# A change to a kernel

A Trainium2 kernel in raw Bass. Each change is traced through the code before it is run; then its result is given, and at the end why.

## The inputs

From the reference program:

~~~python
D_MODEL = 1024
BATCH = 1
SEQ = 512
DEPTH = 1
CHUNK = 64
N_META = 16
D_CONV = D_MODEL // 4
CONV_WIDTH = 31
N_Q_HEADS = 8
N_KV_HEADS = 2
HEAD_DIM = 64
D_ATTN = N_Q_HEADS * HEAD_DIM
D_KV = N_KV_HEADS * HEAD_DIM
WINDOW = 128
N_PREV_CHUNKS = WINDOW // CHUNK - 1
N_HGRN_HEADS = 4
HGRN_DIM = 64
D_HGRN = N_HGRN_HEADS * HGRN_DIM
D_MIX = D_CONV + D_ATTN + D_HGRN
IN_SPLITS = (2 * D_CONV, D_ATTN, D_KV, D_KV, D_HGRN, D_HGRN, D_HGRN, D_HGRN)
D_IN_PROJ = 2 * D_CONV + D_ATTN + 2 * D_KV + 4 * D_HGRN
N_GROUPS = 4
EXPERTS_PER_GROUP = 8
N_EXPERTS = N_GROUPS * EXPERTS_PER_GROUP
TOP_K = 2
D_EXPERT = D_MODEL // 4
EPS = 1e-6
kernel_name = "hymba_chunked_conv_swa_hgrn2_hmoe"
_drawn_inputs = setup_inputs
def setup_inputs(seed: int = 0) -> dict:
    key = jax.random.key(seed)
    ks = jax.random.split(key, 24)
    def n(k, shape, scale):
        return scale * jax.random.normal(k, shape, jnp.float32)
    return {
        "x": n(ks[0], (BATCH, SEQ, D_MODEL), 1.0),
        "meta_tokens": n(ks[1], (N_META, D_MODEL), 1.0),
        "mix_norm": 1.0 + n(ks[2], (DEPTH, D_MODEL), 0.02),
        "w_in": n(ks[3], (DEPTH, D_MODEL, D_IN_PROJ), D_MODEL ** -0.5),
        "conv_dw_w": n(ks[4], (DEPTH, CONV_WIDTH, D_CONV), CONV_WIDTH ** -0.5),
        "conv_dw_b": n(ks[5], (DEPTH, D_CONV), 0.02),
        "conv_ln_g": 1.0 + n(ks[6], (DEPTH, D_CONV), 0.02),
        "conv_ln_b": n(ks[7], (DEPTH, D_CONV), 0.02),
        "attn_sinks": n(ks[8], (DEPTH, N_Q_HEADS), 0.5),
        "hgrn_lb_logits": n(ks[9], (DEPTH, D_HGRN), 0.5),
        "hgrn_norm_g": 1.0 + n(ks[10], (DEPTH, D_HGRN), 0.02),
        "w_out": n(ks[11], (DEPTH, D_MIX, D_MODEL), D_MIX ** -0.5),
        "ffn_norm": 1.0 + n(ks[12], (DEPTH, D_MODEL), 0.02),
        "w_router_group": n(ks[13], (DEPTH, D_MODEL, N_GROUPS), D_MODEL ** -0.5),
        "b_router_group": n(ks[14], (DEPTH, N_GROUPS), 0.01),
        "w_router_expert": n(ks[15], (DEPTH, D_MODEL, N_EXPERTS), D_MODEL ** -0.5),
        "b_router_expert": n(ks[16], (DEPTH, N_EXPERTS), 0.01),
        "w_exp_gate": n(ks[17], (DEPTH, N_EXPERTS, D_MODEL, D_EXPERT), D_MODEL ** -0.5),
        "w_exp_up": n(ks[18], (DEPTH, N_EXPERTS, D_MODEL, D_EXPERT), D_MODEL ** -0.5),
        "w_exp_down": n(ks[19], (DEPTH, N_EXPERTS, D_EXPERT, D_MODEL), D_EXPERT ** -0.5),
        "final_norm": 1.0 + n(ks[20], (D_MODEL,), 0.02),
    }
def setup_inputs(seed=0):
    import zlib
    import numpy as np
    out = dict(_drawn_inputs(seed))
    spreads = {}
    factors = {'conv_ln_g': 9.369,
     'conv_ln_b': 3.949,
     'attn_sinks': 15.319,
     'hgrn_norm_g': 11.845,
     'b_router_group': 11.442,
     'b_router_expert': 12.745,
     'final_norm': 8.67,
     'ffn_norm': 2.673}
    for name, (base, spread) in spreads.items():
        noise = np.random.default_rng([zlib.crc32(name.encode()), seed]).standard_normal(out[name].shape)
        drawn = base * np.exp(spread * noise) if base else spread * noise
        out[name] = __import__('jax').numpy.asarray(drawn.astype(out[name].dtype))
    for name, factor in factors.items():
        out[name] = (out[name] * factor).astype(out[name].dtype)
    return out
~~~

## The kernel

This version passes the check below. Parts that the changes do not touch are left out, as marked.

~~~python
import numpy as np
import concourse.bass as bass
from concourse import mybir
from collections import namedtuple
from contextlib import ExitStack
F32 = mybir.dt.float32
I32 = mybir.dt.int32
U32 = mybir.dt.uint32
ALU = mybir.AluOpType
ACT = mybir.ActivationFunctionType
AX = mybir.AxisListType.X
P = 128
D = 1024
KT = D // P
SEQ = 512
NT = SEQ // P
META = 16
# ... lines 18 to 42 left out
def rows_plan():
    first = [("early", c, [(2 * c + n, ROWS_A * n, ROWS_A) for n in range(2)]) for c in range(EARLY)]
    rest = [("late" if c else "picked", AT_REST + c, [(p, ROWS_B * n, ROWS_B) for n, p in enumerate(ps)]) for c, ps in enumerate(REST)]
    heavy = [("late", p - RING, [(p, 0, 64), (p, 64, 64)]) for p in range(RING, AT_MID)]
    mixed = [("late", HEAVY + m, [(p, 0, 64), (AT_LIGHT + m, 64, 32)] + ([(AT_LIGHT2 + m, 96, 32)] if AT_LIGHT2 + m < NE else []))
             for m, p in enumerate([SLOTS, *range(AT_MID, AT_LIGHT)])]
    plan = [first[0], rest[0], first[1], rest[1], first[2]]
    for i, m in enumerate(mixed):
# ... lines 51 to 62 left out
for _i, (_, _, _blocks) in enumerate(PLAN):
    for _n, (_p, _row, _size) in enumerate(_blocks):
        BLOCKS.append(Block(USE.index(_p), _i, _size, _row, _n == 0, _n + 1 == len(_blocks)))
LAST_OF = [max(n for n, k in enumerate(BLOCKS) if k.s == s) for s in range(NE)]
END_OF = [max(n for n, k in enumerate(BLOCKS) if k.i == i) for i in range(len(PLAN))]
AHEAD = END_OF[1] + 1
KIND = [k for k, _, _ in PLAN]
GATHERED = [i for i, k in enumerate(KIND) if k != "picked"]
PICKED = KIND.index("picked")
def buffer_of(i):
    return GATHERED.index(i) % XS
# ... lines 74 to 77 left out
C_A, C_GATE, C_Q, C_K, C_V = 0, 256, 512, 1024, 1152
C_HQ, C_HF, C_HI, C_HG = 1280, 1536, 1792, 2048
D_IN = 2304
K_ID = 0
K_ONE = K_ID + P
K_EPS = K_ONE + P
K_FIRST = K_EPS + 1
K_TRI = K_FIRST
# ... lines 86 to 97 left out
def shape_constants():
# ... lines 99 to 107 left out
    for n, h in enumerate(LEVELS):
# ... lines 109 to 127 left out
def trunk(nc, x, meta_tokens, mix_norm, w_in, conv_dw_w, conv_dw_b, conv_ln_g, conv_ln_b, attn_sinks,
          hgrn_norm_g, w_out, ffn_norm, w_router_group, b_router_group, w_router_expert,
          b_router_expert, w_exp_gate, w_exp_up, w_exp_down, final_norm, table, normed, expert_out, resid, out):
    ctx = ExitStack()
    with ctx:
# ... lines 133 to 136 left out
        bank = [ctx.enter_context(nc.psum_tensor(f"bank{i}", [P, 512], F32)) for i in range(8)]
        area_w = sb("area_w", [P, KT * D_IN])
        area_x = sb("area_x", [P, NT * D])
        cst = sb("cst", [P, K_ALL])
        cols = sb("cols", [P, 78])
# ... lines 142 to 155 left out
        w_in_sb = area_w[:, :].rearrange("p (k n) -> p k n", k=KT)
        w_out_sb = area_w[:, 0:KT * D].rearrange("p (k n) -> p k n", k=KT)
        xs = area_x[:, :].rearrange("p (j d) -> p j d", j=NT)
        hT = area_h[:, :].rearrange("p (k t) -> p k t", k=KT)
        mixT = area_m[:, :].rearrange("p (k t) -> p k t", k=KT)
        TT = META + SEQ
# ... lines 162 to 181 left out
        meta_x = zt_flat[0:META, 0:D]
# ... lines 183 to 187 left out
        hgrn_cols = [w_in_sb[:, k, C_HQ:C_HQ + 1024] for k in range(3, 7)]
        k2 = hgrn_cols[0].rearrange("p (c i e) -> p c i e", c=NC_, i=2)
        k2m = w_in_sb[:, 7, D_IN - 128:].rearrange("p (i e) -> p i e", i=2)
# ... lines 191 to 210 left out
        ident = cst[:, K_ID:K_ID + P]
        eps = cst[:, K_EPS:K_EPS + 1]
        one = cst[:, K_ONE:K_ONE + 1]
        ss, rstd = stat[:, 0:5], stat[:, 5:10]
        d_cst, d_rest, d_par, d_meta, d_sink = sem("d_cst"), sem("d_rest"), sem("d_par"), sem("d_meta"), sem("d_sink")
        d_x = [sem(f"d_x{j}") for j in range(NT)]
        d_win = [sem(f"d_win{i}") for i in range(8)]
        d_wout = [sem("d_wout0"), sem("d_wout1")]
        d_resid = sem("d_resid")
        rstd_ready = sem("rstd_ready"); xn_ready = sem("xn_ready")
        par_T = sem("par_T"); cols_ready = sem("cols_ready")
        xT_done = sem("xT_done"); metaT = sem("metaT"); hT_v = sem("hT_v"); hT_a = sem("hT_a")
        product = sem("product"); evac = sem("evac"); glu_done = sem("glu_done")
# ... lines 224 to 262 left out
        idx_es, idx_eg = (cut(cols, EARLY).bitcast(I32) for _ in range(2))
        early_row, placed = (cut(cols, 2 * ET).rearrange("p (k j) -> p k j", k=2) for _ in range(2))
        beyond_early = cut(cols, SLOTS)
# ... lines 266 to 277 left out
        both = cut(cst, NT * NE).rearrange("p (j n) -> p j n", j=NT)
# ... lines 279 to 302 left out
        wr_ready = sem("wr_ready"); counts = sem("counts"); order_in = sem("order_in"); ordered = sem("ordered")
        tables = sem("tables"); picks = sem("picks"); ranks = sem("ranks"); match = sem("match"); slots = sem("slots"); routed = sem("routed"); rest_in = sem("rest_in")
        d_gu = [sem(f"d_gu{i}") for i in range(RING)]; d_dn = [sem(f"d_dn{i}") for i in range(RING)]; d_spill = sem("d_spill")
        d_xg = [sem(f"d_xg{i}") for i in range(XS)]; d_sc = [sem(f"d_sc{i}") for i in range(2)]
        xT_made = sem("xT_made"); xT_lo = sem("xT_lo"); xT_hi = sem("xT_hi")
        gu_done = sem("gu_done"); sg_ready = sem("sg_ready"); act_ready = sem("act_ready")
        aT_made = sem("aT_made"); aT_ready = sem("aT_ready"); dn_done = sem("dn_done"); y_lo = sem("y_lo"); y_hi = sem("y_hi")
        nstep = sem("nstep"); first_sum = sem("first_sum")
        m_free = sem("m_free"); m_w = sem("m_w"); m_col = sem("m_col"); m_xg = sem("m_xg")
        m_xT = sem("m_xT"); m_xTa = sem("m_xTa"); m_xTv = sem("m_xTv"); m_gu = sem("m_gu"); m_sg = sem("m_sg"); m_act = sem("m_act")
        m_aT = sem("m_aT"); m_aTr = sem("m_aTr"); m_down = sem("m_down"); m_ylo = sem("m_ylo"); m_yhi = sem("m_yhi"); m_sc = sem("m_sc")
        summed = sem("summed"); ostat = sem("ostat"); o_ready = sem("o_ready"); d_out = sem("d_out")
        passed = sem("passed")
        PROD = (["gate0", "gate1", "a0", "a1", "hq0", "hq1", "hg0", "hg1", "hf0", "hf1", "k",
                 "v0", "v1", "v2", "v3", "vm"])
        WITH_META = ["gate0", "gate1", "a0", "a1", "hf0", "hf1", "k"]
        COL = {"gate0": C_GATE, "gate1": C_GATE + P, "a0": C_A, "a1": C_A + P, "hq0": C_HQ, "hq1": C_HQ + P,
               "hg0": C_HG, "hg1": C_HG + P, "hf0": C_HF, "hf1": C_HF + P, "k": C_K}
        LOADS = [(C_GATE, 256), (C_A, 256), (C_HQ, 256), (C_HG, 256), (C_HF, 256), (C_K, 256), (C_HI, 256), (C_Q, 512)]
        LOAD_OF = {"gate": 0, "a": 1, "hq": 2, "hg": 3, "hf": 4, "k": 5, "v": 6}
        EVAC = [n for n in PROD if n not in ("a0", "a1")]
        def made(n):
            return PROD.index(n) + 1
        def taken(n):
            return EVAC.index(n) + 1
        HALF = TT // 2
        ONE_BANK = {"hq0": 6, "hq1": 7, "hg0": 6, "hg1": 7, "v0": 2, "v1": 3, "v2": 0, "v3": 1, "vm": 2}
        def banks_of(n):
            if n in WITH_META:
                first_bank = 2 * (WITH_META.index(n) % 3)
                return [first_bank, first_bank + 1]
            return [ONE_BANK[n]]
        def pbank(n):
# ... lines 336 to 341 stand in the diff
            sp.dma_start(w_gate_up[slot][:, 1], of(w_exp_up).rearrange("(p k) n -> p k n", k=KT)).then_inc(d, 16)
        def load_gate_up(sp, of, slot, d):
            load_gate(sp, of, slot, d)
            load_up(sp, of, slot, d)
        def load_down(sp, of, slot, d):
            sp.dma_start(w_down[slot], of(w_exp_down).rearrange("(f p) n -> p f n", f=2)).then_inc(d, 16)
        def mixer_sync(sp):
# ... lines 349 to 358 stand in the diff
                sp.dma_start(w_out_sb[:, :, i * 512:(i + 1) * 512], wo_v[:, :, i * 512:(i + 1) * 512]).then_inc(d_wout[i], 16)
            sp.wait_ge(g_done, 14)
            sp.dma_start(xs, x[0].rearrange("(j p) d -> p j d", p=P)).then_inc(d_resid, 16)
            def of(s_):
                return lambda w: w[0, s_]
            sp.wait_ge(y_h, 2)
            load_gate_up(sp, of(0), 0, d_gu[0])
            load_gate_up(sp, of(2), 2, d_gu[2])
            load_down(sp, of(2), 2, d_dn[2])
            load_gate(sp, of(3), 3, d_gu[3])
            load_down(sp, of(3), 3, d_dn[3])
            sp.wait_ge(y_a, 2 * NT)
            load_gate_up(sp, of(1), 1, d_gu[1])
            load_down(sp, of(1), 1, d_dn[1])
            load_up(sp, of(3), 3, d_gu[3])
            sp.wait_ge(wr_ready, 1)
            load_gate_up(sp, of(4), 4, d_gu[4])
            load_down(sp, of(4), 4, d_dn[4])
            sp.wait_ge(oproj, 2 * NT)
            load_down(sp, of(0), 0, d_dn[0])
            load_gate_up(sp, of(5), 5, d_gu[5])
            load_down(sp, of(5), 5, d_dn[5])
            sp.wait_ge(h2_done, 2 * NT)
            sp.dma_start(resid.rearrange("(j p) d -> p j d", p=P), xs).then_inc(d_spill, 16)
            sp.wait_ge(d_spill, 16)
            sp.wait_ge(xf_ready, NT)
            load_gate_up(sp, of(6), 6, d_gu[6])
        def mixer_scalar(act):
            an = [0]
            def step(ins):
                an[0] += 1
                ins.then_inc(a_step, 1)
                act.wait_ge(a_step, an[0])
            act.dma_start(cst[:, 0:K_FIRST], table[:, 0:K_FIRST]).then_inc(d_cst, 16)
            act.dma_start(rows[0:62, :], conv_dw_w[0].rearrange("t (c p) -> (t c) p", p=P)).then_inc(d_par, 16)
            act.dma_start(rows[62:70, :], mix_norm[0].rearrange("(c p) -> c p", p=P)).then_inc(d_par, 16)
            for i, a in enumerate((conv_dw_b, conv_ln_g, conv_ln_b, hgrn_norm_g)):
                act.dma_start(rows[70 + 2 * i:72 + 2 * i, :], a[0].rearrange("(c p) -> c p", p=P)).then_inc(d_par, 16)
            act.dma_start(rows[78:86, :], ffn_norm[0].rearrange("(c p) -> c p", p=P)).then_inc(d_par, 16)
# ... lines 398 to 416 stand in the diff
                i = int(n[1:]) if n[1:].isdigit() else int(n[-1]) if n[-1].isdigit() else 0
                if n.startswith("gate"):
                    nc.scalar.activation(sig[:, i, 0:HALF], half_of(n, 0), ACT.Sigmoid).then_inc(a_step, 1); an[0] += 1
                    nc.scalar.activation(sig[:, i, HALF:], half_of(n, 1), ACT.Sigmoid).then_inc(evac, 1)
                elif n.startswith("hq"):
                    nc.scalar.activation(qf[:, i, :], src[:, :], ACT.Silu).then_inc(evac, 1)
                elif n.startswith("hg"):
                    nc.scalar.activation(mixT[:, 6 + i, :], src[:, :], ACT.Silu).then_inc(evac, 1)
                elif n.startswith("hf"):
                    nc.scalar.activation(zt[:, i, 0:HALF], half_of(n, 0), ACT.Identity).then_inc(a_step, 1); an[0] += 1
                    nc.scalar.activation(zt[:, i, HALF:], half_of(n, 1), ACT.Identity).then_inc(evac, 1)
                    if i == 1:
                        act.wait_ge(evac, taken(n))
                        act.wait_ge(a_step, an[0])
                        act.preload_act_table_set("natural_log_exp_and_others")
                        step(nc.scalar.activation(lf, zt, ACT.Abs))
                        step(nc.scalar.activation(lf, lf, ACT.Exp, scale=-1.0))
                        nc.scalar.activation(b, lf, ACT.Ln, bias=one).then_inc(softplus, 1)
                        act.wait_ge(gates, 2)
                        nc.scalar.activation(kf, kf, ACT.Exp, scale=-1.0).then_inc(kf_ready, 1)
                elif n == "k":
                    for g in range(2):
                        for half in range(2):
                            dst, s = slice(half * HD, half * HD + HD), slice(g * HD, g * HD + HD)
                            nc.scalar.activation(kT[dst, g, 0:HALF], half_of(n, 0)[s, :], ACT.Copy).then_inc(a_step, 1); an[0] += 1
                            last = nc.scalar.activation(kT[dst, g, HALF:], half_of(n, 1)[s, :], ACT.Copy)
                            if g == half == 1:
                                last.then_inc(evac, 1)
                            else:
                                last.then_inc(a_step, 1); an[0] += 1
                elif n == "vm":
                    act.wait_ge(pads, 1)
                    for j in range(1, NT):
                        nc.scalar.activation(vp[HD:HD + META, j, :], src[0:META, 0:P], ACT.Copy).then_inc(a_step, 1); an[0] += 1
                    nc.scalar.activation(vm[0:META, :], src[0:META, 0:P], ACT.Copy).then_inc(a_step, 1); an[0] += 1
                    for ti in range(2):
                        s = src[32 * ti + 32:32 * ti + 32 + META, :]
                        nc.scalar.activation(v2m[0:META, ti, :], s[:, 0:HD], ACT.Copy).then_inc(a_step, 1); an[0] += 1
                        last = nc.scalar.activation(v2m[HD:HD + META, ti, :], s[:, HD:P], ACT.Copy)
# ... lines 456 to 459 left out
                elif n.startswith("v"):
                    nc.scalar.activation(va[:, i, :], src[:, 0:P], ACT.Copy).then_inc(a_step, 1); an[0] += 1
                    if i + 1 < NT:
                        nc.scalar.activation(vp[0:HD, i + 1, :], src[HD:P, 0:P], ACT.Copy).then_inc(a_step, 1); an[0] += 1
                    s = src[:, P:P + 256].rearrange("p (i h e) -> p i h e", i=2, h=2)
                    for cp in range(2):
                        for hp in range(2):
                            last = nc.scalar.activation(v2[hp * HD:hp * HD + HD, 2 * i + cp, :, :],
                                                        s[cp * HD:cp * HD + HD, :, hp, :], ACT.Copy)
# ... lines 469 to 483 left out
            for ti in range(2):
                src = bank[5 + ti][:, :].rearrange("p (r h e) -> p r h e", r=4, h=2)
                for hp in range(2):
                    nc.scalar.activation(k2[hp * HD:hp * HD + HD, 0::2, ti, :], src[0:HD, :, hp, :], ACT.Copy).then_inc(k2_a, 1)
            def queries_out(i):
                act.wait_ge(q_made, i + 1)
                nc.scalar.activation(qT[:, i, :], bank[QUERY_BANK[i]][:, :], ACT.Copy, scale=HD ** -0.5).then_inc(q_out, 1)
# ... lines 491 to 496 left out
            nc.scalar.activation(ed[0][:, 0, :], ed[0][:, 0, :], ACT.Exp, scale=-0.5).then_inc(crstd, 1)
            act.wait_ge(cnorm, 2)
            for i in range(2):
                nc.scalar.activation(mixT[:, i, :], mixT[:, i, :], ACT.Silu, scale=cols[:, 72 + i:73 + i],
                                     bias=cols[:, 74 + i:75 + i]).then_inc(y_c, 1)
# ... lines 502 to 505 left out
            def head_factor(ti):
                act.wait_ge(ms_done, ti + 1)
                step(nc.scalar.activation(o_factor[:, ti, :], bank[7][:, :], ACT.Ln, bias=eps))
                nc.scalar.activation(o_factor[:, ti, :], o_factor[:, ti, :], ACT.Exp, scale=-0.5).then_inc(orstd, 1)
# ... lines 510 to 517 left out
            def tile_a(u):
# ... lines 519 to 522 left out
                nc.scalar.activation(pa[0:lo, :], bank[5][0:lo, :], ACT.Copy).then_inc(pa_ready, 1)
            def heads_out(u):
# ... lines 525 to 529 left out
                nc.scalar.activation(mixT[:, 2 + 2 * g:4 + 2 * g, p * P:(p + 1) * P], src, ACT.Copy).then_inc(y_a, 1)
            def second_norm(j):
                act.wait_ge(h2_done, 2 * j + 2)
                step(nc.scalar.activation(xf[:, j, :], xs[:, j, :], ACT.Square, accum_out=ss[:, j:j + 1]))
                step(nc.scalar.activation(rstd[:, j:j + 1], ss[:, j:j + 1], ACT.Ln, bias=eps, scale=1.0 / D))
                nc.scalar.activation(rstd[:, j:j + 1], rstd[:, j:j + 1], ACT.Exp, scale=-0.5).then_inc(fstat, 1)
            def router_half(j):
                act.wait_ge(xfT, 2 * j + 2)
                src = bank[TURN_BANK[j, 1]][:, :].rearrange("p (k t) -> p k t", k=4)
                nc.scalar.activation(mixT[:, 4:8, j * P:(j + 1) * P], src, ACT.Copy).then_inc(hfT_a, 1)
# ... lines 540 to 550 left out
                if u > 0:
                    tile_a(u)
                if u == 1:
                    head_squares(1)
                if u == U - 1:
                    router_half(1)
                heads_out(u)
                if u < 2:
                    head_factor(u)
                if u == U - 2:
                    router_half(0)
                if u >= 4 and u % 2 == 0:
                    second_norm(u // 2 - 2)
            router_half(2)
            second_norm(2)
            second_norm(3)
            def weights():
                act.wait_ge(gdiff, 1)
                nc.scalar.activation(gexp, gexp, ACT.Exp).then_inc(gprob, 1)
                act.wait_ge(ediff, 1)
                nc.scalar.activation(wd, wd, ACT.Exp).then_inc(eprob, 1)
                act.preload_act_table_set("silu_and_others")
            return weights
        def mixer_vector(dve):
            vn = [0]
            def step(ins):
                vn[0] += 1
                ins.then_inc(v_step, 1)
                dve.wait_ge(v_step, vn[0])
            def mark(ins):
                vn[0] += 1
                ins.then_inc(v_step, 1)
                return vn[0]
# ... lines 584 to 606 stand in the diff
                dve.wait_ge(product, made(n))
                mark(V.tensor_tensor(glu[:, i, TAPS - 1:TAPS - 1 + HALF], half_of(n, 0), sig[:, i, 0:HALF], ALU.mult))
                V.tensor_tensor(glu[:, i, TAPS - 1 + HALF:], half_of(n, 1), sig[:, i, HALF:], ALU.mult).then_inc(glu_done, 1)
            dve.wait_ge(glu_done, 2)
            dve.wait_ge(v_step, vn[0])
            last = [0, 0]
            for t in range(TAPS):
                for i in range(2):
                    src = glu[:, i, META + t:META + t + SEQ]
                    w = cols[:, 2 * t + i:2 * t + i + 1]
                    if t == 0:
                        last[i] = mark(V.tensor_scalar(mixT[:, i, :], src, w, cols[:, 70 + i:71 + i], ALU.mult, ALU.add))
                    else:
                        dve.wait_ge(v_step, last[i])
                        ins = V.scalar_tensor_tensor(out=mixT[:, i, :], in0=src, scalar=w, in1=mixT[:, i, :],
                                                     op0=ALU.mult, op1=ALU.add)
                        if t == TAPS - 1:
                            ins.then_inc(conv_done, 1)
                        else:
                            last[i] = mark(ins)
            dve.wait_ge(d_rest, 16)
            dve.wait_ge(softplus, 1)
            V.scalar_tensor_tensor(out=lf, in0=zt, scalar=0.0, in1=b, op0=ALU.min, op1=ALU.subtract).then_inc(gates, 1)
            V.scalar_tensor_tensor(out=kf, in0=zt, scalar=0.0, in1=b, op0=ALU.max, op1=ALU.add).then_inc(gates, 1)
            dve.wait_ge(gates, 2)
            for i in range(2):
                mark(V.tensor_tensor_scan(b[:, i, 0:META], cst[:, K_ONE:K_ONE + META], lf[:, i, 0:META], 0.0, ALU.mult, ALU.add))
                ins = V.tensor_tensor_scan(b[:, i, META:], cst[:, K_RESET:K_RESET + SEQ], lf[:, i, META:], 0.0, ALU.mult, ALU.add)
                if i == 0:
                    mark(ins)
                else:
                    ins.then_inc(b_ready, 1)
            dve.wait_ge(b_ready, 1)
            dve.wait_ge(v_step, vn[0])
            bc = b[:, :, META:].rearrange("p i (c t) -> p i c t", t=CHUNK)
            mark(V.tensor_tensor(dm, b[:, :, META - 1:META].to_broadcast([P, 2, META]), b[:, :, 0:META], ALU.subtract))
            V.tensor_tensor(ed[0].rearrange("p i (c t) -> p i c t", t=CHUNK),
                            bc[:, :, :, CHUNK - 1:CHUNK].to_broadcast([P, 2, NC_, CHUNK]), bc, ALU.subtract).then_inc(lev_d, 1)
            def level_decay(l):
# ... lines 646 to 648 left out
                mid = bl[:, :, :, h - 1:h].to_broadcast([P, 2, SEQ // (2 * h), h])
# ... lines 650 to 721 left out
            def normal(u):
# ... lines 723 to 727 left out
                V.tensor_tensor(sc[i][:, :, lo:], sc[i][:, :, lo:], rs[i].unsqueeze(2).to_broadcast([P, 4, DW - lo]), ALU.mult)\
# ... lines 729 to 737 left out
            def hgrn_out(ti):
                dve.wait_ge(orstd, ti + 1)
                step(V.tensor_tensor(o_sb[:, ti, :], o_sb[:, ti, :], o_factor[:, ti, :], ALU.mult))
                V.scalar_tensor_tensor(out=mixT[:, 6 + ti, :], in0=o_sb[:, ti, :], scalar=cols[:, 76 + ti:77 + ti],
# ... lines 742 to 745 left out
            for n in range(2 * (nl + 1)):
                ti, l = n % 2, (nl - n // 2)
                dve.wait_ge(g_done, n + 1)
                m = cst[:, K_MASK + l * CHUNK:K_MASK + (l + 1) * CHUNK].unsqueeze(1).to_broadcast([P, NC_, CHUNK])
# ... lines 750 to 763 left out
            def residual(i):
# ... lines 765 to 768 left out
                h = xs[:, j, n * 512:(n + 1) * 512]
                V.tensor_tensor(h, h, bank[7][:, :], ALU.add).then_inc(h2_done, 1)
            def normed_rows(j):
# ... lines 772 to 775 left out
                V.scalar_tensor_tensor(out=xf[:, j, :], in0=xs[:, j, :], scalar=rstd[:, j:j + 1], in1=gain,
# ... lines 777 to 789 left out
            def select(js, logits_in, n_logits):
                dve.wait_ge(logits, n_logits)
                for j in js:
                    dve.wait_ge(fstat, j + 1)
                    after(j, V.scalar_tensor_tensor(out=logit[:, j, :], in0=logits_in[:, j * NR:(j + 1) * NR], scalar=rstd[:, j:j + 1],
# ... lines 795 to 808 left out
                for j in js:
                    ready(j)
                    after(j, V.scalar_tensor_tensor(out=groups_of(ev[:, j, :]),
                                                    in0=oh4[:, j, :].unsqueeze(2).to_broadcast([P, NG, EPG]), scalar=NEG,
# ... lines 813 to 838 left out
            def build_codes():
# ... lines 840 to 842 left out
                for c, ps in enumerate(REST):
                    for n, e in enumerate(ps):
# ... lines 845 to 848 left out
            def early_rows():
                dve.wait_ge(ranks, 1)
                step(V.tensor_tensor(early_of, picked[:, :, 0:ET, 0:SLOTS],
                                     rank_early[:, :, 0:SLOTS].unsqueeze(1).to_broadcast([P, 2, ET, SLOTS]), ALU.mult))
                step(V.tensor_reduce(early_row, early_of, AX, ALU.add))
                by_row = [P, 2 * ET, ROWS_A]
                V.tensor_tensor(early_slot, cst[:, K_IOTA:K_IOTA + ROWS_A].unsqueeze(1).to_broadcast(by_row),
                                early_row.rearrange("p k j -> p (k j)").unsqueeze(2).to_broadcast(by_row), ALU.is_equal).then_inc(match, 1)
# ... lines 857 to 860 left out
            def early_known():
                mark(V.tensor_tensor(rank[:, 0:ET, :], rank_early, code.unsqueeze(1).to_broadcast([P, ET, NE]), ALU.add))
# ... lines 863 to 870 left out
            for u in range(U):
# ... lines 872 to 885 left out
                if u == 3:
                    dve.wait_ge(d_rt, 64)
                    V.tensor_tensor(wr, wr, ffn_gain.unsqueeze(2).to_broadcast([P, KT, NR]), ALU.mult).then_inc(wr_ready, 1)
# ... lines 889 to 904 left out
            mark(V.tensor_tensor(early_val, picked[:, :, 0:ET, 0:SLOTS],
                                 tok2[:, :, 0:ET].unsqueeze(3).to_broadcast([P, 2, ET, SLOTS]), ALU.mult))
# ... lines 907 to 918 left out
            V.tensor_tensor(gexp, logit[:, :, 0:NG], gm.unsqueeze(2).to_broadcast([P, NT, NG]), ALU.subtract).then_inc(gdiff, 1)
# ... lines 920 to 926 left out
            def sort_in():
# ... lines 928 to 943 left out
                V.tensor_tensor(rest_is.rearrange("p (e r) -> p e r", e=len(REST[0])),
                                cst[:, K_IOTA + 1:K_IOTA + 1 + ROWS_B].unsqueeze(1).to_broadcast(by_rest),
                                rest_rank.unsqueeze(2).to_broadcast(by_rest), ALU.is_equal).then_inc(rest_in, 1)
# ... lines 947 to 964 left out
            def words():
# ... lines 966 to 971 left out
                mark(V.tensor_tensor(rank, rank, packed.unsqueeze(1).to_broadcast([P, NT, NE]), ALU.add))
# ... lines 973 to 975 left out
                step(V.tensor_tensor(rank, rank, packed.unsqueeze(1).to_broadcast([P, NT, NE]), ALU.add))
                two = [P, 2, NT, NE]
                step(V.tensor_tensor(of_pick, picked, rank.unsqueeze(1).to_broadcast(two), ALU.mult))
                step(V.tensor_reduce(w_f, of_pick, AX, ALU.add))
                step(V.tensor_copy(word, w_f))
            def places():
# ... lines 982 to 991 left out
                mark(V.scalar_tensor_tensor(out=row_x, in0=over_blk, scalar=-float(BC), in1=over_by, op0=ALU.mult, op1=ALU.add))
                step(V.scalar_tensor_tensor(out=col_x, in0=over_blk, scalar=float(COLUMNS), in1=fq, op0=ALU.add, op1=ALU.add))
                mark(V.copy_predicated(col_f, beyond, col_x))
                step(V.copy_predicated(row_f, beyond, row_x))
                by_block = [P, 2 * NT, NCOL]
                blocks = block_is.rearrange("p k j b -> p (k j) b")
                step(V.tensor_tensor(blocks, cst[:, K_IOTA:K_IOTA + NCOL].unsqueeze(1).to_broadcast(by_block),
                                     col_f.rearrange("p k j -> p (k j)").unsqueeze(2).to_broadcast(by_block), ALU.is_equal))
                mark(V.tensor_tensor(blocks, blocks,
                                     tok2.rearrange("p k j -> p (k j)").unsqueeze(2).to_broadcast(by_block), ALU.mult))
                for k in range(2):
                    for j in range(0, NT, 2):
                        V.tensor_tensor(slot_is[:, k, j:j + 2, :], cst[:, K_IOTA:K_IOTA + P].unsqueeze(1).to_broadcast([P, 2, P]),
                                        row_f[:, k, j:j + 2].unsqueeze(2).to_broadcast([P, 2, P]), ALU.is_equal).then_inc(match, 1)
            def index():
                dve.wait_ge(slots, 2)
                step(V.tensor_scalar(idx_s, bank[7][:, 0:NCOL], float(FAR), None, ALU.add))
                V.tensor_scalar(idx_g, idx_s, FAR + SEQ - 1, None, ALU.bitwise_and).then_inc(routed, 1)
            def spare_in():
                step(V.tensor_tensor(diag[0:NE, :], incl[0:NE, :], ident[0:NE, 0:NE], ALU.mult))
                step(V.tensor_reduce(incl_col[0:NE, :], diag[0:NE, :], AX, ALU.add))
                V.tensor_scalar(upto[0:NE, :], cst[0:NE, K_IOTA:K_IOTA + NE], incl_col[0:NE, :], None, ALU.is_ge).then_inc(order_in, 1)
            def spares():
                dve.wait_ge(ordered, 3)
                mark(V.tensor_scalar(tab[0:1, 1:1 + MORE], bank[7][0:1, NE:2 * NE], float(NE - 1), None, ALU.min))
                step(V.tensor_copy(tab[0:1, 0:1], incl[0:1, NE - 1:NE]))
                dve.wait_ge(gprob, 1)
                step(V.tensor_reduce(gsum, gexp, AX, ALU.add))
                dve.wait_ge(eprob, 1)
                step(V.tensor_scalar(w1, wd, 1.0, None, ALU.add))
                step(V.tensor_tensor(w1, w1, gsum, ALU.mult))
                step(V.reciprocal(w1, w1))
                V.tensor_tensor(w2, w1, wd, ALU.mult).then_inc(tables, 1)
            return sort_in, order, experts, words, places, index, spare_in, spares
# ... lines 1026 to 1047 stand in the diff
                    for o in [o for o in before if i in banks_of(o)][-1:]:
                        if o[0] == "a":
                            pe.wait_ge(glu_done, int(o[1]) + 1)
                        else:
                            pe.wait_ge(evac, taken(o))
            def product_of(n):
                freed(n)
                out_b = pbank(n)
                if n == "vm":
                    pe.wait_ge(d_win[5], 16)
                    pe.wait_ge(d_win[6], 16)
                    for k in range(KT):
                        for q, c0 in enumerate((C_V, C_HI, C_HI + P)):
                            ins = T.matmul(out_b[32 * q:32 * q + META, 0:P], hT[:, k, 0:META], w_in_sb[:, k, c0:c0 + P],
                                           start=(k == 0), stop=(k == KT - 1), tile_position=(0, 32 * q))
                elif n[0] == "v":
                    pe.wait_ge(d_win[5], 16)
                    pe.wait_ge(d_win[6], 16)
                    t0 = META + P * int(n[1])
                    for c0, n0, w in ((C_V, 0, P), (C_HI, P, 256)):
                        for k in range(KT):
                            ins = T.matmul(out_b[:, n0:n0 + w], hT[:, k, t0:t0 + P], w_in_sb[:, k, c0:c0 + w],
                                           start=(k == 0), stop=(k == KT - 1))
                else:
                    pe.wait_ge(d_win[LOAD_OF[n.rstrip("0123")]], 16)
                    for k in range(KT):
                        w = w_in_sb[:, k, COL[n]:COL[n] + P]
                        if n in WITH_META:
                            for h in range(2):
                                ins = T.matmul(half_of(n, h), w, hT[:, k, h * HALF:(h + 1) * HALF], start=(k == 0), stop=(k == KT - 1))
                        else:
# ... lines 1079 to 1085 stand in the diff
                    pe.wait_ge(d_rest, 16)
                    pe.wait_ge(evac, taken("hg1"))
                    for i in range(2):
                        ins = T.matmul(bank[7][:, :], mean, mixT[:, i, :], start=(i == 0), stop=(i == 1))
                    ins.then_inc(mean_done, 1)
            pe.wait_ge(kb_ready, 1)
            pe.wait_ge(cen_done, 2)
            for ti in range(2):
                for r in range(4):
                    T.transpose(bank[5 + ti][:, r * P:(r + 1) * P], kb[:, ti, META + r * P:META + (r + 1) * P], ident)
                ins = T.transpose(bank[7][0:META, ti * P:(ti + 1) * P], kb[:, ti, 0:META], ident)
                ins.then_inc(kbT, 1)
            rest = [(i, k) for i in range(4) for k in range(KT)]
            def some_queries(count):
                for i, k in rest[:count]:
                    if k == 0 and i == 0:
                        pe.wait_ge(d_win[7], 16)
                    if i == 3 and k == 0:
                        pe.wait_ge(q_out, 2)
                    ins = T.matmul(bank[QUERY_BANK[i]][:, :], w_in_sb[:, k, C_Q + i * P:C_Q + (i + 1) * P], hT[:, k, META:],
                                   start=(k == 0), stop=(k == KT - 1))
                    if k == KT - 1:
                        ins.then_inc(q_made, 1)
                del rest[:count]
            pe.wait_ge(evac, taken("k"))
            some_queries(KT)
            pe.wait_ge(evac, len(EVAC))
            pe.wait_ge(k2_a, 4)
            pe.wait_ge(k2_v, 6)
            for c in range(NC_):
                o = bank[c // 4][:, (c % 4) * P:(c % 4) * P + P].rearrange("p (i e) -> p i e", i=2)
                for ti in range(2):
                    for hp in range(2):
                        s = slice(hp * HD, hp * HD + HD)
# ... lines 1120 to 1184 left out
            def turn(u):
# ... lines 1186 to 1191 left out
                for h in range(4):
                    T.transpose(bank[5][0:HD + META - lo, h * P:(h + 1) * P], sc[i][:, h, lo:HD + META], ident)
                    ins = T.transpose(bank[6][:, h * P:(h + 1) * P], sc[i][:, h, HD + META:], ident)
# ... lines 1195 to 1228 left out
            def router_turn(j, n):
                pe.wait_ge(h2_done, 2 * j + n + 1)
                for k in range(4):
                    ins = T.transpose(bank[TURN_BANK[j, n]][:, k * P:(k + 1) * P], xs[:, j, (4 * n + k) * P:(4 * n + k + 1) * P], ident)
# ... lines 1233 to 1299 left out
        def mixer_gpsimd(pool):
            Q = nc.gpsimd
            pool.wait_ge(product, 1)
            Q.dma_start(rbias[:, 0:NG], b_router_group[0:1, :].to_broadcast([P, NG])).then_inc(d_rt, 16)
            Q.dma_start(rbias[:, NG:], b_router_expert[0:1, :].to_broadcast([P, NE])).then_inc(d_rt, 16)
            Q.dma_start(gain, ffn_norm[0:1, :].to_broadcast([P, D])).then_inc(d_gain, 16)
# ... lines 1306 to 1312 left out
        def turn_x(T, src):
            cols_of = src.rearrange("p (d k) -> p k d", k=KT)
            for k in range(KT):
                ins = T.transpose(bank[2 + k // 4][:, (k % 4) * P:(k % 4 + 1) * P], cols_of[:, k, :], ident)
# ... lines 1317 to 1330 left out
        def turn_act(T):
            return T.transpose(bank[4][:, 0:P], ab, ident)
        def turn_act_small(T):
            return T.transpose(bank[4][:, 0:BC], ab[BC:P, :], ident[BC:P, BC:P])
# ... lines 1335 to 1361 left out
        def rows_back(queue, k):
            for j in range(NT):
                queue.dma_start(ye[k][:, j, :], expert_out[k * SEQ + j * P:k * SEQ + (j + 1) * P, :]).then_inc(d_x[j], 16)
        def experts_sync(sp):
# ... lines 1366 to 1378 left out
            sp.dma_start(xs, resid.rearrange("(j p) d -> p j d", p=P)).then_inc(d_resid, 16)
# ... lines 1380 to 1394 left out
            for j in range(NT):
                sp.wait_ge(o_ready, j + 1)
                n = D if j < NT - 1 else D // 2
                sp.dma_start(out[0, j * P:(j + 1) * P, 0:n], xs[:, j, 0:n]).then_inc(d_out, 16)
            sp.wait_ge(d_out, 16 * (NT + 1))
        def experts_scalar(act, weights):
            A_ = nc.scalar
            def x_half(i):
                act.wait_ge(xT_made, i + 1)
                A_.activation(xT_half(i, 0), bank_half(0)[:, :, 0:rows_of(i)], ACT.Copy).then_inc(xT_lo, 1)
            def x_halves(i):
                x_half(i)
                A_.activation(xT_half(i, 1), bank_half(1)[:, :, 0:rows_of(i)], ACT.Copy).then_inc(xT_hi, 1)
            def act_turned(b_):
                act.wait_ge(aT_made, b_ + 1)
                n = 2 * BLOCKS[b_].size
                A_.activation(aT[:, 0:n], bank[4][:, 0:n], ACT.Copy).then_inc(aT_ready, 1)
            def y_both(b_):
# ... lines 1413 to 1416 left out
                if k.size == BC:
                    A_.activation(y_part(yb[k.i % 2], k.row, 0), src[0:BC, :], ACT.Copy).then_inc(y_lo, 1)
                    A_.activation(y_part(yb[k.i % 2], k.row, 1), src[BC:P, :], ACT.Copy).then_inc(y_hi, 1)
                else:
                    for q in range(4):
                        ins = A_.activation(y_quarter(yb[k.i % 2], k.row, q), src[q * 32:(q + 1) * 32, 0:256], ACT.Copy)
# ... lines 1423 to 1432 left out
            def y_out(b_):
# ... lines 1434 to 1438 left out
                if k.size == BC:
                    A_.activation(y_part(yb[k.i % 2], k.row, 0), src[0:BC, :], ACT.Copy).then_inc(y_lo, 1)
                else:
                    A_.activation(y_quarter(yb[k.i % 2], k.row, 0), src[0:32, 0:256], ACT.Copy)
                    A_.activation(y_quarter(yb[k.i % 2], k.row, 1), src[32:64, 0:256], ACT.Copy).then_inc(y_lo, 1)
# ... lines 1444 to 1457 left out
            with act.If(more > 0):
                with act.Fori(0, more) as m:
                    act.wait_ge(m_xT, m + 1)
                    A_.activation(xT_half(0, 0), bank_half(0), ACT.Copy).then_inc(m_xTa, 1)
# ... lines 1462 to 1464 left out
                    A_.activation(y_part(yb[0], 0, 0), bank[5][0:BC, :], ACT.Copy).then_inc(m_ylo, 1)
# ... lines 1466 to 1471 left out
            for j in range(NT):
                act.wait_ge(summed, j + 1)
                A_.activation(area_w[:, JUNK:JUNK + D], xs[:, j, :], ACT.Square, accum_out=ss[:, j:j + 1]).then_inc(nstep, 1)
                act.wait_ge(nstep, 2 * j + 1)
                A_.activation(rstd[:, j:j + 1], ss[:, j:j + 1], ACT.Ln, bias=eps, scale=1.0 / D).then_inc(nstep, 1)
                act.wait_ge(nstep, 2 * j + 2)
                A_.activation(rstd[:, j:j + 1], rstd[:, j:j + 1], ACT.Exp, scale=-0.5).then_inc(ostat, 1)
            act.wait_ge(o_ready, NT + 1)
            act.dma_start(out[0, ET * P:, D // 2:], xs[:, ET, D // 2:]).then_inc(d_out, 16)
        def experts_vector(dve, sort_in, order, experts, words, places, index, spare_in, spares):
# ... lines 1482 to 1517 left out
            index()
# ... lines 1519 to 1540 left out
            def row_sum(j):
                dve.wait_ge(d_resid, 32)
                dve.wait_ge(d_x[j], 16 + 32)
                V.scalar_tensor_tensor(out=xs[:, j, :], in0=ye[0][:, j, :], scalar=w1[:, j:j + 1], in1=xs[:, j, :],
                                       op0=ALU.mult, op1=ALU.add).then_inc(first_sum, 1)
                dve.wait_ge(first_sum, j + 1)
                V.scalar_tensor_tensor(out=xs[:, j, :], in0=ye[1][:, j, :], scalar=w2[:, j:j + 1], in1=xs[:, j, :],
                                       op0=ALU.mult, op1=ALU.add).then_inc(summed, 1)
            def row_norm(j):
# ... lines 1550 to 1552 left out
                for c in [slice(0, D)] if j < NT - 1 else [slice(0, D // 2), slice(D // 2, D)]:
                    V.scalar_tensor_tensor(out=xs[:, j, c], in0=xs[:, j, c], scalar=rstd[:, j:j + 1], in1=gain_out[:, c],
# ... lines 1555 to 1672 left out
        def experts_gpsimd(pool):
# ... lines 1674 to 1677 left out
            def rows_in(i):
                n = ET * P if KIND[i] == "early" else SEQ
                c = GATHERED.index(i) - XS
# ... lines 1681 to 1704 left out
            Q.dma_start(gain_out, final_norm.rearrange("(a d) -> a d", a=1).to_broadcast([P, D])).then_inc(d_gain, 16)
# ... lines 1706 to 1776 left out
~~~

## The check

Each version is built for the chip and then run in the instruction-level simulator with its race detector on. The run must end, and the outputs must be finite and agree with the reference within bounds. A version can fail by a data race, a semaphore race, a deadlock, NaN or inf, wrong values, a read of memory that it has not written, or a refusal by the build. The simulator fills memory that was never written with NaN and refuses most reads of bytes that still belong to an earlier tile.

## Change 1, to the kernel above

~~~diff
--- before.py
+++ after.py
@@ -336,6 +336,15 @@
             return bank[banks_of(n)[0]]
         def half_of(n, h):
             return bank[banks_of(n)[h]][:, 0:HALF]
+        NORMS = [0, 1, NT, 2, 3]
+        def turned(j, k):
+            c = k % 2 * 2 * P + j % 2 * P
+            return bank[(2, 3, 4, 5)[k // 2] if j < 2 else (6, 7, 4, 5)[k // 2]][:, c:c + P]
+        def turned_pair(h, k):
+            c = k % 2 * 2 * P
+            return bank[((2, 3, 4, 5), (6, 7, 4, 5))[h][k // 2]][:, c:c + 2 * P]
+        def hT_pair(h, k):
+            return hT[:, k, META + 2 * P * h:META + 2 * P * (h + 1)]
         def load_gate(sp, of, slot, d):
             sp.dma_start(w_gate_up[slot][:, 0], of(w_exp_gate).rearrange("(p k) n -> p k n", k=KT)).then_inc(d, 16)
         def load_up(sp, of, slot, d):
@@ -349,10 +358,11 @@
             sp.dma_start(meta_x[:, :], meta_tokens).then_inc(d_meta, 16)
             for j in range(NT):
                 sp.dma_start(xs[:, j, :], x[0, j * P:(j + 1) * P, :]).then_inc(d_x[j], 16)
-            sp.dma_start(cst[:, K_FIRST:], table[:, K_FIRST:]).then_inc(d_rest, 16)
             w_v = w_in[0].rearrange("(k p) n -> p k n", p=P)
             for i, (c0, n) in enumerate(LOADS):
                 sp.dma_start(w_in_sb[:, :, c0:c0 + n], w_v[:, :, c0:c0 + n]).then_inc(d_win[i], 16)
+                if i == 1:
+                    sp.dma_start(cst[:, K_FIRST:], table[:, K_FIRST:]).then_inc(d_rest, 16)
             sp.wait_ge(q_made, 4)
             wo_v = w_out[0].rearrange("(k p) n -> p k n", p=P)
             for i in range(2):
@@ -398,19 +408,26 @@
             act.dma_start(sink[:, :], attn_sinks.to_broadcast([P, NQ])).then_inc(d_sink, 16)
             act.wait_ge(d_cst, 16)
             act.preload_act_table_set("natural_log_exp_and_others")
-            for j in [4, 0, 1, 2, 3]:
-                rws = META if j == 4 else P
-                src = meta_x[:, :] if j == 4 else xs[:, j, :]
-                act.wait_ge(d_meta if j == 4 else d_x[j], 16)
+            def first_norm(j):
+                rws = META if j == NT else P
+                src = meta_x[:, :] if j == NT else xs[:, j, :]
+                act.wait_ge(d_meta if j == NT else d_x[j], 16)
                 junk = area_g[0:rws, 2 * (TAPS - 1 + TT):2 * (TAPS - 1 + TT) + D]
                 step(nc.scalar.activation(junk, src, ACT.Square, accum_out=ss[0:rws, j:j + 1]))
                 step(nc.scalar.activation(rstd[0:rws, j:j + 1], ss[0:rws, j:j + 1], ACT.Ln, bias=eps[0:rws], scale=1.0 / D))
                 nc.scalar.activation(rstd[0:rws, j:j + 1], rstd[0:rws, j:j + 1], ACT.Exp, scale=-0.5).then_inc(rstd_ready, 1)
-            act.wait_ge(rstd_ready, 5)
-            act.wait_ge(xT_done, NT)
+                act.wait_ge(rstd_ready, NORMS.index(j) + 1)
+            def turned_out(h):
+                act.wait_ge(xT_done, 2 * h + 2)
+                for k in range(1, KT, 2):
+                    nc.scalar.activation(hT_pair(h, k), turned_pair(h, k), ACT.Copy, scale=cols[:, 62 + k:63 + k]).then_inc(hT_a, 1)
+            for j in NORMS[0:3]:
+                first_norm(j)
             act.wait_ge(cols_ready, 1)
-            for k in range(1, KT, 2):
-                nc.scalar.activation(hT[:, k, META:], bank[k][:, :], ACT.Copy, scale=cols[:, 62 + k:63 + k]).then_inc(hT_a, 1)
+            turned_out(0)
+            for j in NORMS[3:]:
+                first_norm(j)
+            turned_out(1)
             for n in EVAC:
                 act.wait_ge(product, made(n))
                 src = pbank(n)
@@ -584,23 +601,28 @@
             V = nc.vector
             mark(V.memset(glu[:, :, 0:TAPS - 1], 0.0))
             V.memset(vp[:, :, :], 0.0).then_inc(pads, 1)
+            def normed_x(j):
+                dve.wait_ge(rstd_ready, NORMS.index(j) + 1)
+                src, rws = (meta_x[:, :], META) if j == NT else (xs[:, j, :], P)
+                V.tensor_scalar(src, src, rstd[0:rws, j:j + 1], None, ALU.mult).then_inc(xn_ready, 1)
+            def turned_out(h):
+                dve.wait_ge(xT_done, 2 * h + 2)
+                for k in range(0, KT, 2):
+                    V.tensor_scalar(hT_pair(h, k), turned_pair(h, k), cols[:, 62 + k:63 + k], None, ALU.mult).then_inc(hT_v, 1)
+            normed_x(0)
+            normed_x(1)
             dve.wait_ge(par_T, 1)
             mark(V.tensor_copy(ffn_gain, bank[6][:, 78:86]))
             V.tensor_copy(cols[:, :], bank[6][:, 0:78]).then_inc(cols_ready, 1)
+            normed_x(NT)
             dve.wait_ge(cols_ready, 1)
-            for n, j in enumerate([4, 0, 1, 2, 3]):
-                dve.wait_ge(rstd_ready, n + 1)
-                if j == 4:
-                    V.tensor_scalar(meta_x[:, :], meta_x[:, :], rstd[0:META, 4:5], None, ALU.mult).then_inc(xn_ready, 1)
-                else:
-                    V.tensor_scalar(xs[:, j, :], xs[:, j, :], rstd[:, j:j + 1], None, ALU.mult).then_inc(xn_ready, 1)
-                if j == 0:
-                    dve.wait_ge(metaT, 1)
-                    V.tensor_tensor(hT[:, :, 0:META], bank[7][:, 0:P].rearrange("p (k t) -> p k t", k=KT),
-                                    cols[:, 62:70].unsqueeze(2).to_broadcast([P, KT, META]), ALU.mult).then_inc(hT_v, 1)
-            dve.wait_ge(xT_done, NT)
-            for k in range(0, KT, 2):
-                V.tensor_scalar(hT[:, k, META:], bank[k][:, :], cols[:, 62 + k:63 + k], None, ALU.mult).then_inc(hT_v, 1)
+            turned_out(0)
+            dve.wait_ge(metaT, 1)
+            V.tensor_tensor(hT[:, :, 0:META], bank[7][:, 0:P].rearrange("p (k t) -> p k t", k=KT),
+                            cols[:, 62:70].unsqueeze(2).to_broadcast([P, KT, META]), ALU.mult).then_inc(hT_v, 1)
+            normed_x(2)
+            normed_x(3)
+            turned_out(1)
             dve.wait_ge(evac, taken("gate1"))
             for i in range(2):
                 n = f"a{i}"
@@ -1026,22 +1048,35 @@
         def mixer_tensor(pe):
             T = nc.tensor
             pe.wait_ge(d_cst, 16)
+            def turn_tile(j):
+                pe.wait_ge(xn_ready, NORMS.index(j) + 1)
+                for k in range(KT):
+                    ins = T.transpose(turned(j, k), xs[:, j, k * P:(k + 1) * P], ident)
+                ins.then_inc(xT_done, 1)
+            def half_product(n, h):
+                for k in range(KT):
+                    ins = T.matmul(half_of(n, h), w_in_sb[:, k, COL[n]:COL[n] + P], hT[:, k, h * HALF:(h + 1) * HALF],
+                                   start=(k == 0), stop=(k == KT - 1))
+                return ins
+            turn_tile(0)
             pe.wait_ge(d_par, 112)
             T.transpose(bank[6][:, 0:86], rows[:, :], ident[0:86, 0:86]).then_inc(par_T, 1)
-            pe.wait_ge(xn_ready, 1)
+            turn_tile(1)
+            pe.wait_ge(xn_ready, NORMS.index(NT) + 1)
             for k in range(KT):
                 ins = T.transpose(bank[7][:, k * META:(k + 1) * META], meta_x[:, k * P:(k + 1) * P], ident[0:META, 0:META])
             ins.then_inc(metaT, 1)
-            for j in range(NT):
-                pe.wait_ge(xn_ready, j + 2)
-                if j == 0:
-                    pe.wait_ge(cols_ready, 1)
-                    pe.wait_ge(hT_v, 1)
-                for k in range(KT):
-                    ins = T.transpose(bank[k][:, j * P:(j + 1) * P], xs[:, j, k * P:(k + 1) * P], ident)
-                ins.then_inc(xT_done, 1)
+            pe.wait_ge(d_win[0], 16)
             pe.wait_ge(hT_v, 5)
             pe.wait_ge(hT_a, 4)
+            half_product("gate0", 0)
+            turn_tile(2)
+            turn_tile(3)
+            half_product("gate1", 0)
+            pe.wait_ge(hT_v, 9)
+            pe.wait_ge(hT_a, 8)
+            half_product("gate0", 1).then_inc(product, 1)
+            half_product("gate1", 1).then_inc(product, 1)
             def freed(n):
                 before = PROD[:PROD.index(n)]
                 for i in banks_of(n):
@@ -1079,7 +1114,7 @@
                             ins = T.matmul(out_b[:, :], w, hT[:, k, META:], start=(k == 0), stop=(k == KT - 1))
                 ins.then_inc(product, 1)
             mean = cst[:, K_MEAN:K_MEAN + P]
-            for n in PROD:
+            for n in PROD[2:]:
                 product_of(n)
                 if n == "v0":
                     pe.wait_ge(conv_done, 2)
~~~

### Trace

1. Hunks in order.
- Hunk 1 adds `NORMS = [0, 1, 4, 2, 3]`, `turned`, `turned_pair` and `hT_pair`. Tiles 0 and 1 go to banks 2, 3, 4, 5; tiles 2 and 3 go to banks 6, 7, 4, 5.
- Hunk 2 moves the `d_rest` DMA behind the load `d_win[1]`.
- Hunk 3 (ScalarE): norms in `NORMS` order; odd k evacuated per pair; `hT_a` rises to 8.
- Hunk 4 (VectorE): `normed_x`, even k per pair, meta copy moved; `hT_v` rises to 9.
- Hunk 5 (TensorE): `turn_tile`, `half_product`; gate0 and gate1 are made by hand in halves.
- Hunk 6: the loop runs over `PROD[2:]`.

2. Hunk 2. The printed readers of the later constants wait `d_rest, 16` (VectorE before the scans, TensorE before `mean`). That count is independent of issue position, and `ident`, `eps`, `one` lie below `K_FIRST` under `d_cst`.

3. Layout. `turned(j, k)` has `c = k%2*256 + j%2*128`. j=0, k=0: bank 2, 0:128. j=1, k=1: bank 2, 384:512. j=3, k=3: bank 7, 384:512. j=2, k=7: bank 5, 256:384. `turned_pair(h, k)` spans `c:c+256` of the same bank, tiles 2h and 2h+1 side by side. `hT_pair(0, k)` is tokens 16:272 and `hT_pair(1, k)` is 272:528, with TT = 528. Shapes are [128, 256] fp32 on both sides, PSUM to SBUF, legal for both engines.

4. Counts. ScalarE raises `rstd_ready` for 0, 1, meta, 2, 3, giving 1 to 5; VectorE waits `NORMS.index(j) + 1` in the same order and raises `xn_ready` 1 to 5. TensorE waits 1 (tile 0), 2 (tile 1), 3 (meta), 4, 5. `xT_done` is 2 after tile 1 and 4 after tile 3, as `2 * h + 2` asks. `hT_v` is 4 after pair 0, 5 after the meta copy, 9 after pair 1; `hT_a` is 4, then 8. Each semaphore has one incrementing engine, and all constants agree.

5. Is there a cycle? VectorE's `par_T` wait needs TensorE past `turn_tile(0)`, which needs `xn_ready` 1, already issued. `normed_x(NT)` needs `rstd_ready` 3, raised before ScalarE waits on `cols_ready`. `hT_v` 5 needs `xT_done` 2 and `metaT`, both issued by TensorE before its wait. `normed_x(2)` needs `rstd_ready` 4, behind ScalarE's `turned_out(0)`, which needs only `xT_done` 2 and `cols_ready`. Every chain ends.

6. Reuse of banks by TensorE. `turn_tile(1)` writes banks 2 to 5 while VectorE may copy `bank[6]`: different banks. The meta transposes write bank 7. `turn_tile(2)` writes 6, 7, 4, 5 after `pe.wait_ge(hT_v, 5)` and `pe.wait_ge(hT_a, 4)`. Those cover the pair 0 reads of banks 4 and 5 and the meta read of bank 7. The `bank[6]` parameter copies precede `dve.wait_ge(cols_ready, 1)`, hence precede `hT_v` 1.

7. Gate products. `banks_of("gate0")` is [0, 1], `banks_of("gate1")` is [2, 3]. HALF = 264. `half_product("gate0", 0)` reads `hT[:, k, 0:264]`, inside the meta columns 0:16 and pair 0's 16:272, all written by `hT_v` 5 and `hT_a` 4. `half_product("gate1", 0)` writes bank 2, whose pair 0 reads ended under the same waits. Half 1 reads 264:528 after `hT_v` 9 and `hT_a` 8 and writes banks 1 and 3. Both gates' columns, 256:512, come with `d_win[0]`. Each bank holds one group with its own `start`. `product` rises to 1 and 2 on the last matmuls; matmuls complete in program order, so half 0 is covered.

8. Removed waits. `freed` for gate0 and gate1 had no earlier product on those banks. a0 takes banks 4, 5 after `hT_v` 9 and `hT_a` 8; a1 takes banks 0, 1 after `evac` of gate0. hq0 on bank 6 also follows the 9 and 8 waits. The removed `act.wait_ge(rstd_ready, 5)` now stands inside `first_norm`, which also orders the shared `junk` writes through `step`. GpSimd's `product` 1 wait still implies that all of `hT` is written, so the `meta_x` and `xs` readers are done.

9. The two `turned_out` functions against each other. Before, VectorE read `bank[k]` for even k and ScalarE for odd k, so never one bank. Now the bank index is `k // 2`. For h=0, VectorE reads k=0 from `bank[2][:, 0:256]` and ScalarE reads k=1 from `bank[2][:, 256:512]`; likewise k=2/3 in bank 3, k=4/5 in bank 4, k=6/7 in bank 5. All reads cover 128 partitions, so every quadrant is shared. Does a wait separate them? ScalarE waits `cols_ready, 1` and `xT_done, 2`. VectorE waits `cols_ready, 1` and `xT_done, 2`, with `normed_x(NT)` before both. ScalarE never waits on `hT_v`, VectorE never on `hT_a` before these reads. The same increments release both, and both walk banks 2, 3, 4, 5 in the same order.

10. For h=1 both wait `xT_done, 4`. ScalarE's last norm feeds VectorE's `normed_x(3)`, which feeds `turn_tile(3)`, so both engines sit idle at that wait and are released by one increment. VectorE starts on `bank[6][:, 0:256]`, ScalarE on `bank[6][:, 256:512]`, then 7, 4, 5 in step. The Trainium skill, page "PSUM — Partial Sum Buffer", states that two different engines on one bank and quadrant at once raise a collision error, a ScalarE read with a VectorE read included and at disjoint columns too, and that colliding reads mostly return wrong data. These eight pairs of reads are unordered on every schedule.

11. What tempers this: the bytes are disjoint and both accesses are reads, so a detector that works by address alone would stay silent, and the values of steps 3 to 8 are right. How the simulator's detector treats two readers of one bank, the Trainium skill does not say. The printed passing code has ScalarE and VectorE sharing work in other places (`k2_a`/`k2_v`, `y_lo`/`y_hi`), but the VectorE lines there are left out and decide nothing here.

12. Weighing. Counts, cycles, first writes and bank reuse by TensorE all close on quoted waits. One fault stays open: ScalarE and VectorE read the same PSUM bank and quadrants with no order, first bank 2 after `xT_done` 2, and almost simultaneously bank 6 after `xT_done` 4. The forecast is a failure as a PSUM bank conflict, with a fair chance of a pass if read against read at disjoint columns goes unreported.

Verdict before the run: it fails with a data race (chance of passing: 36 in 100).

### Result

The version failed with a data race.

~~~text
PsumBankConflict: PSUM bank conflict (core 0): Activation READ(bank2) and the earlier DVE READ(bank2) both use PSUM bank 2, partitions 0-31, and nothing orders them: the earlier instruction is DVE instruction #8 and engine Activation is only synchronized with DVE instructions through #6.
Prior Instruction I-1303 : DVE TensorScalarPtr wait:S[xT_done]>=2 out=[dt.float32@area_h_set+16:[[4224, 128], [1, 256]]] in=[dt.float32@bank2_set:[[512, 128], [1, 256]], dt.float32@cols_set+62:[[78, 128], [1, 1]]] op0=AluOpType.mult reverse0=False op1=AluOpType.bypass reverse1=False apply_transpose=False is_tensor_scalar_addr=False is_scalar_tensor_tensor=False is_tensor_tensor_scan=False negate_second_output=False  update:S[hT_v]++1
Current Instruction I-655 : ACT Activation wait:S[xT_done]>=2 out=[dt.float32@area_h_set+544:[[4224, 128], [1, 256]]] in=[dt.float32@bank2_set+256:[[512, 128], [1, 256]], 0, dt.float32@cols_set+63:[[78, 128], [1, 1]], 0] func=ActivationFunctionType.Copy  update:S[hT_a]++1
~~~

## Trying a fix

Steps 9 and 10 found it. DVE #8 is the `turned_pair(0, 0)` read; Activation's is `turned_pair(0, 1)`, both in bank 2. `cols_ready` covers DVE only through #6. Splitting k by whole bank mends all eight pairs without adding a wait.

~~~diff
--- before.py
+++ after.py
@@ -420,5 +420,5 @@
             def turned_out(h):
                 act.wait_ge(xT_done, 2 * h + 2)
-                for k in range(1, KT, 2):
+                for k in (2, 3, 6, 7):
                     nc.scalar.activation(hT_pair(h, k), turned_pair(h, k), ACT.Copy, scale=cols[:, 62 + k:63 + k]).then_inc(hT_a, 1)
             for j in NORMS[0:3]:
@@ -608,5 +608,5 @@
             def turned_out(h):
                 dve.wait_ge(xT_done, 2 * h + 2)
-                for k in range(0, KT, 2):
+                for k in (0, 1, 4, 5):
                     V.tensor_scalar(hT_pair(h, k), turned_pair(h, k), cols[:, 62 + k:63 + k], None, ALU.mult).then_inc(hT_v, 1)
             normed_x(0)
~~~

VectorE now reads banks 2 and 4, then 6 and 4; ScalarE reads 3 and 5, then 7 and 5. Each engine still makes four copies per half, so `hT_v` 5 and 9 and `hT_a` 4 and 8 hold, and every k is written once. VectorE's meta read of bank 7 precedes ScalarE's through `hT_v` 5, `turn_tile(2)` and `xT_done` 4. The remaining risk is a second fault in later left-out lines that the stop at bank 2 hid. Chance of passing: 88 in 100.

The patched version passed the check.

The run confirms that splitting k by whole bank cures the conflict in both halves; the patched version was not run on a chip. No wait was added, all counts stayed, and the two engines can still evacuate in parallel. It gives up nothing of the change: the even and odd assignment that it drops stood before the change as well. The two loops were tested together only, and each needs the other so that every k is copied once per half.

## Why change 1 failed

Two engines may not touch one bank and 32-partition quadrant unordered, reads and disjoint columns included; the Trainium skill, page "PSUM — Partial Sum Buffer", states it. Before the change each k had its own `bank[k]`, so even k on VectorE and odd k on ScalarE never met in a bank.

By that page a chip would raise a collision error and likely return wrong data when the reads overlap; not run on a chip.

The trace in hindsight. Step 9 decided the case, and it holds: it found the pair of reads that the message names. Step 10 supplied the rule; its h=1 conflicts on banks 6, 7, 4, 5 do not appear in the message, and the patched version does not have them. The result settles the doubt of steps 11 and 12: the detector reports a read against a read at disjoint columns of one bank. Step 2 covered only the printed readers of the late constants, and step 8's remark on GpSimd follows from the printed waits, though the placements of the buffers that GpSimd then fills are left out.

To carry over. When a change repacks PSUM so that several slices share a bank, recompute the bank that each ScalarE and VectorE evacuation reads, and check that the two engines get different banks, different 32-partition quadrants of a bank, or a semaphore between them. Disjoint columns and read-only access do not make a shared bank and quadrant safe.
